# A change to a kernel

A Trainium2 kernel in raw Bass. Each change is traced through the code before it is run; then its result is given, and at the end why.

## The inputs

From the reference program:

~~~python
D_MODEL = 1024
BATCH = 1
SEQ = 512
DEPTH = 1
HEAD_DIM = 64
N_FOX_HEADS = 8
N_SB_HEADS = 8
FOX_WIDTH = N_FOX_HEADS * HEAD_DIM
SB_WIDTH = N_SB_HEADS * HEAD_DIM
N_GROUPS = 4
EXPERTS_PER_GROUP = 4
N_EXPERTS = N_GROUPS * EXPERTS_PER_GROUP
TOP_K_EXPERTS = 2
D_FF_EXPERT = D_MODEL // 2
Q_BLOCK = 128
RMS_EPS = 1e-6
N_MOD = 6
IN_SPLITS = (
    FOX_WIDTH, 2 * FOX_WIDTH, 3 * FOX_WIDTH,
    3 * FOX_WIDTH + N_FOX_HEADS,
    3 * FOX_WIDTH + N_FOX_HEADS + SB_WIDTH,
    3 * FOX_WIDTH + N_FOX_HEADS + 2 * SB_WIDTH,
    3 * FOX_WIDTH + N_FOX_HEADS + 3 * SB_WIDTH,
    3 * FOX_WIDTH + N_FOX_HEADS + 3 * SB_WIDTH + D_MODEL,
)
N_IN = 3 * FOX_WIDTH + N_FOX_HEADS + 3 * SB_WIDTH + 2 * D_MODEL
DEPTH_2 = 2
N_A_LAYERS = (DEPTH_2 + 1) // 2
N_C_LAYERS = DEPTH_2 // 2
D_FF = 4 * D_MODEL
EPS = 1e-6
NEG = -1e30
CONV_WIDTH = D_MODEL // 2
CONV_GROUPS = 8
CONV_K = 3
MLA_HEADS = 8
MLA_NOPE = 64
MLA_ROPE = 32
MLA_V = 64
MLA_KV_RANK = 256
ROPE_THETA = 10000.0
def setup_inputs(seed=0):
    out = dict(first_inputs(seed))
    for name, value in second_inputs(seed + 1).items():
        if name != "x":
            out[name + "_2"] = value
    return out
def setup_inputs(seed=0):
    import zlib
    import numpy as np
    out = dict(_drawn_inputs(seed))
    spreads = {}
    factors = {'norm1_g': 5.952,
     'b_forget': 6.237,
     'norm2_g': 3.916,
     'router_group_b': 7.004,
     'router_expert_b': 8.0,
     'a_q_norm_2': 8.0,
     'a_kv_norm_2': 5.044,
     'c_cmp_pe_k_2': 8.0}
    for name, (base, spread) in spreads.items():
        noise = np.random.default_rng([zlib.crc32(name.encode()), seed]).standard_normal(out[name].shape)
        drawn = base * np.exp(spread * noise) if base else spread * noise
        out[name] = jnp.asarray(drawn.astype(out[name].dtype))
    for name, factor in factors.items():
        out[name] = (out[name] * factor).astype(out[name].dtype)
    return out
~~~

## The kernel

This version passes the check below. Parts that the changes do not touch are left out, as marked.

~~~python
import numpy as np
import concourse.bass as bass
from concourse import mybir
F32 = mybir.dt.float32
F32R = mybir.dt.float32r
BF16 = mybir.dt.bfloat16
I32 = mybir.dt.int32
ALU = mybir.AluOpType
ACT = mybir.ActivationFunctionType
AX = mybir.AxisListType
P = 128
D = 1024
T = 512
NT = T // P
ND = D // P
W = 512
# ... lines 17 to 20 left out
MASKED = -1.0e30
FAR = 1.0e33
DH = 64
# ... lines 24 to 30 left out
NSA_H, NSA_G, NSA_R = 16, 4, 4
CMP_LEN, CMP_STRIDE = 32, 16
# ... lines 33 to 36 left out
VEC_AT = {}
# ... lines 38 to 68 left out
def constants():
    f = np.float32
    p = np.arange(P)[:, None]
    j = np.arange(T)[None, :] - (T - P)
    ident = np.eye(P, dtype=f)
    caus = np.where(j <= p, 0.0, MASKED).astype(f)
    strict = np.where(np.arange(P)[None, :] < p, 0.0, MASKED).astype(f)
    tok = np.arange(T).reshape(NT, P).T.astype(f)
    end = np.arange(NCMP + 1) * CMP_STRIDE + CMP_LEN - 1
    end[NCMP] = T
    centre = (np.arange(NCMP + 1) * CMP_STRIDE + (CMP_LEN - 1) / 2.0).astype(f)
    centre[NCMP] = 0.0
    cmp_row = np.where(end[None, None, :] <= tok[:, :, None], 0.0, MASKED).astype(f)
    cmp_col = np.where(end[:, None] <= np.arange(T)[None, :], 0.0, MASKED).astype(f)
    has = np.tile((np.arange(T) >= end[0]).astype(f), (NSA_H, 1))
    key_rows = np.zeros((6, 2 * T + P), f)
    key_rows[0:3] = np.concatenate([np.arange(T), np.arange(T), np.tile(centre, NSA_G)]).astype(f)
    key_rows[3, 0:T], key_rows[4, T:2 * T], key_rows[5, 2 * T:] = 1.0, 1.0, 1.0
    later_keys = np.where(np.arange(P)[:, None] <= np.arange(P)[None, :], 0.0, MASKED).astype(f)
    inv = (f(10000.0) ** (-np.arange(16, dtype=f) / f(16))).astype(f)
    ang = tok[:, :, None].astype(f) * inv[None, None, :]
    slopes = (2.0 ** (-8.0 * np.arange(1, NSA_H + 1) / NSA_H)).astype(f)
    slope_parts, rest = [], slopes.astype(np.float64)
    for _ in range(3):
        high = (rest.astype(f).view(np.uint32) & np.uint32(0xFFFF0000)).view(f)
# ... lines 94 to 104 stand in the diff
        sel[h, h, :] = 1.0
    first = np.tile(-np.arange(PER_GROUP, dtype=f) + PER_GROUP, (P, 1))
    base = np.tile(np.arange(EXPERTS, dtype=f) * P, (P, 1))
    spare = np.tile(np.arange(8, dtype=f)[:, None], (1, EXPERTS)).reshape(1, 8 * EXPERTS)
    return {
        "k_ident": ident, "k_caus": caus, "k_strict": strict,
        "k_cmp_row": cmp_row.reshape(P, P), "k_cmp_col": cmp_col, "k_has": has, "k_key_rows": key_rows,
        "k_later_keys": later_keys, "k_slopes": np.stack(slope_parts),
        "k_slope_cols": np.tile(np.stack(slope_parts, 1).reshape(-1), (P, 1)).astype(f), "k_pick": pick.reshape(P, 6 * P),
        "k_cos": np.cos(ang).astype(f).reshape(P, NT * 16), "k_sin": np.sin(ang).astype(f).reshape(P, NT * 16),
        "k_tri": tri, "k_ones": np.ones((P, T), f),
        "k_sel": sel.reshape(NH1, NH1 * P), "k_first": first, "k_base": base, "k_spare": spare,
    }
def program(nc, a, out):
    def sb(name, shape, dt=F32):
        return nc.alloc_sbuf_tensor(name, shape, dt)
    def sem(name):
        return nc.alloc_semaphore(name)
    X = sb("X", [P, NT, D])
    ht_at = nc.sbuf_base
    HT = sb("HT", [P, ND, T])
    HTH = nc.alloc_sbuf_tensor_at("HTH", [P, ND, T], F32R, offset=ht_at)
    htl_at = nc.sbuf_base
    HTL = sb("HTL", [P, ND, T], F32R)
    wh_at = nc.sbuf_base
    WH = sb("WH", [P, 2, 2, W], F32R)
    wl_at = nc.sbuf_base
    WL = sb("WL", [P, 2, 2, W], F32R)
    KCH = sb("KCH", [P, 4, NCMP + 1], F32R)
    KCL = sb("KCL", [P, 4, NCMP + 1], F32R)
    RING = sb("RING", [P, SLOTS, KK, W])
# ... lines 136 to 159 left out
    PB = [nc.alloc_psum_tensor(f"PB{i}", [P, T], F32) for i in range(8)]
    def big(at, *shape):
        n = int(np.prod(shape))
# ... lines 163 to 216 left out
    pv, normed, recip = sem("pv_done"), sem("normed"), sem("recip_ready")
    sb_beta, sb_scan = sem("sb_sigmoids_ready"), sem("sb_products_ready")
    o_tp, o_ht = sem("O_transposed"), sem("OT_written")
    r_lt = sem("route_logits_copied")
    r_mm, r_exp_in, r_exp, r_oh, r_rank, routed = (sem(f"route_{x}") for x in
                                                   ("logits", "exp_in", "exp", "onehot", "rank", "done"))
    zeroed, zero_out, sent = sem("zero_tile"), sem("dispatch_cleared"), sem("rows_dispatched")
    x_tp, x_ht, gu_done, silu_done, act_done, a_tp, a_ht, down_done, y_ev = (
        sem(f"moe_{x}") for x in ("rows_transposed", "rows_T", "gate_up", "silu", "act",
                                  "act_transposed", "act_T", "down", "y_copied"))
    half_merged = sem("half_merged")
    xs_in, y_out = [sem(f"moe_rows_in{m}") for m in range(2)], [sem(f"moe_y_stored{m}") for m in range(2)]
    spare_in, gathered = sem("spare_weights_in"), [sem(f"y_gathered{i}") for i in range(NT)]
    l_sq, l_sum, l_ms, l_rms, l_c, conv_in = (sem(f"latent_{x}") for x in
                                              ("squares", "sums", "ms", "rms", "normed", "conv_input"))
    m_qn, m_kn, m_tp, m_ht = sem("q_roped"), sem("k_roped"), sem("mla_transposed"), sem("mla_T")
    c_mm, c_dve, c_act = (sem(f"cmp_{x}") for x in ("products", "vector", "scalar"))
    pair_high, sums_in = sem("pair_high"), sem("forget_sums_ready")
    zero_done, consts_cast = sem("pads_written"), sem("constants_cast")
    swg_high, swg_low, gates_sig, gates_has, g_in = (sem(f"gate_{x}") for x in ("high", "low", "sigmoid", "masked", "rows_in"))
# ... lines 237 to 242 stand in the diff
    ci_ready, c_bc, c_used = (sem(f"sums_{x}") for x in ("weights", "spread", "used"))
    stored = sem("output_stored")
    ADAB, MODR = BIG[0:1, 0:6 * D], BIG[0:1, 6 * D:12 * D]
    VROWS, MROWS = BIG[0:NVEC, 12 * D:12 * D + P], BIG[0:48, 12 * D + P:12 * D + 2 * P]
    TMPB = BIG[:, 12 * D + 2 * P:12 * D + 3 * P]
    BF = sb("BF", [NH1, 1])
    QA, KA, QB, KB = (big(2048 * i, 4, T) for i in range(4))
    VA, VB, GB = big(8192, NT, 512), big(10240, NT, 512), big(12288, NH1, T)
    OT, MT, SIG = big(0, ND, T), big(4096, ND, T), big(8192, 8, T)
    GBS = NAT[:, :, T:D]
    FY, FA, FN, FG = (NAT[0:NH1, i, 0:T] for i in range(4))
    EXACT = ([SCORE[:, d, :] for d in range(4)] + [QS[:, d, :] for d in range(2)]
             + [PT[:, d, :, :].rearrange("p a b -> p (a b)") for d in range(2)])
    XS = [HT[:, 2 * i:2 * i + 2, :].rearrange("p a b -> p (a b)") for i in range(2)]
    XST = [HT[:, 4 + 2 * i:6 + 2 * i, :].rearrange("p a (b c) -> p (a b) c", b=4) for i in range(2)]
    SG = [NAT[:, 0, i * DFF:(i + 1) * DFF] for i in range(2)]
    ACTT = [NAT[:, 1, i * DFF:(i + 1) * DFF].rearrange("p (a b) -> p a b", a=4) for i in range(2)]
    YN = [NAT[:, 2 + i, :] for i in range(2)]
    SPW = big(0, 6, KK, W)
# ... lines 262 to 279 left out
    def small(*shape, parts=P):
        n = int(np.prod(shape))
# ... lines 282 to 300 left out
    SL3 = sb("SL3", [P, NSA_H])
    F = 4
    def over(name, start, shape, dt=F32):
        return nc.alloc_sbuf_tensor_at(name, shape, dt, offset=start)
    Q2 = over("Q2", big_at, [P, ND, T])
    NKA = over("NKA", big_at + 4096 * F, [P, 2 * NSA_G, T], F32R)
    NKB = over("NKB", big_at + 8192 * F, [P, 2 * NSA_G, T], F32R)
    NVA = over("NVA", big_at + 12288 * F, [P, 2 * NT * NSA_G * P + DH])
    key_c, later_c, row_c, col_c, pick_c, has_c = (8192, 9344, 9472, 9600, 10112, 10880)
    KEYC = over("KEYC", big_at + key_c * F, [P, 2 * T + P])
    LATERC = over("LATERC", big_at + later_c * F, [P, P])
    ROWC = over("ROWC", big_at + row_c * F, [P, NT, CMP_LEN])
    COLC = over("COLC", big_at + col_c * F, [CMP_LEN, T])
    PICKC = over("PICKC", big_at + pick_c * F, [P, 2, 3, P])
    HASC = over("HASC", big_at + has_c * F, [48, T])
    CWS = over("CWS", nat_at + 64 * F, [P, 2, CMP_LEN // 2, DH])
    small_at = [nat_at + 2112 * F]
    def tiny(name, shape, dt=F32):
        at_ = small_at[0]
        small_at[0] += -(-int(np.prod(shape[1:])) * F // 32) * 32
        assert small_at[0] <= nat_at + 4096 * F
        return over(name, at_, shape, dt)
    PER, CW2 = tiny("PER", [CMP_LEN, 2, DH]), tiny("CW2", [DH, 2, DH])
    PET, BC, HD = tiny("PET", [P, 2, CMP_LEN // 2]), tiny("BC", [DH, 2]), tiny("HD", [DH, 2, NSA_G, NCMP])
    VCA, PICK = tiny("VCA", [CMP_LEN, NSA_G * P + DH]), tiny("PICK", [P, 2, 3, P], F32R)
    SLP = tiny("SLP", [P, NSA_H, 3])
    ZS = [over("ZSK", score_at, [P, NSA_G, T]), over("ZSV", pt_at, [P, NSA_G, T])]
    SWGH = over("SWGH", score_at, [P, ND, 48], F32R)
    SWGL = over("SWGL", score_at + 384 * F, [P, ND, 48], F32R)
    PROB = over("PROB", score_at, [P, 4, T])
    OUP = [over("OUP0", pt_at, [P, 3, T]), over("OUP1", nat_at + 64 * F, [P, 3, T])]
# ... lines 332 to 338 stand in the diff
    KCA, KCB = KCH, KCL
    H1 = big(0, FF // P, T)
    def rows_at(p):
        return 32 * (p % 4) + 6 * (p // 4)
    NSA_BLOCKS = [(h, b, j) for h in range(NSA_H) for b in range(3) for j in range(1 if b == 2 else NT)]
    MAX_TURNS = [(b, m) for b in range(2) for m in range(3)] + [(2, 0)]
    MAX_PARTS = [(3,), (2, 0), (1,)]
    MAX_ORDER = ([(h, *t) for h in range(2) for t in MAX_TURNS[0:6]] + [(h, 2, 0) for h in range(2)]
                 + [(h, *t) for h in range(2, NSA_H) for t in MAX_TURNS])
    MAX_NO = {t: n for n, t in enumerate(MAX_ORDER)}
    PER_HEAD = len(NSA_BLOCKS) // NSA_H
    block = nc.Block()
    with block as blk:
        @blk.sync
        def _(sp):
            def load(n, src, kk=KK, width=W, turn=0, per_turn=0):
                if n >= SLOTS:
                    sp.wait_ge(chunk_begun, n - SLOTS + 2 + turn * per_turn)
                sp.dma_start(slot(n, kk, width), src).then_inc(arrived[n % SLOTS], 16)
            def halves(n, w, c0, k0=0, turn=0, per_turn=0):
# ... lines 359 to 432 left out
            for h in range(NSA_H):
                at_, src = rows_at(h // 2) + 3 * (h % 2), DH if h % 2 == 0 else 0
                for b in range(3):
                    sp.wait_ge(o_free, 3 * h + b + 1)
                    sp.dma_start(SUMS[at_ + b:at_ + b + 1, :], RST[src:src + 1, b, :]).then_inc(rs_in[h % 2], 16)
# ... lines 438 to 466 left out
        def keys(i, kind, b):
# ... lines 468 to 471 left out
        def move_probs(eng, copy, kind, n0, it, U, u, i, b):
# ... lines 473 to 475 left out
            rows = m[0][1]
            src = PB[4 + u % 2][0:rows, 0:len(m) * P]
            copy(PT[0:rows, u % 2, 0:len(m), :], src.rearrange("p (a b) -> p a b", b=P)).then_inc(ev[u % 2], 1)
# ... lines 479 to 499 left out
        def _(act):
            chain = [0]
            def link(ins):
                ins.then_inc(act_chain, 1)
                chain[0] += 1
                act.wait_ge(act_chain, chain[0])
# ... lines 506 to 509 left out
            def later(dst, src):
                act.dma_start(dst, src).then_inc(aux_in, 16)
# ... lines 512 to 515 left out
            for name, rows in VECS:
# ... lines 517 to 519 left out
                first(VROWS[VEC_AT[name]:VEC_AT[name] + rows, :], src.rearrange("a (r p) -> (a r) p", p=P))
# ... lines 521 to 581 left out
            def pair_highs(kind, it, p):
# ... lines 583 to 586 left out
                for m, src in enumerate((q, k)):
                    at_ = bass.ds(it * 2 + p, 1)
                    ins = nc.scalar.copy(PAIR_H[p][:, m, :], src[:, at_, :].rearrange("p a b -> p (a b)"))
# ... lines 590 to 593 left out
            def attention(kind):
# ... lines 595 to 597 left out
                with act.Fori(0, turns) as it:
                    n0 = AHEAD + u0 + it * U
                    for s in range(U + lag):
                        if kind in ("fox", "sb") and s in (0, NT):
                            pair_highs(kind, it, s // NT)
                        if s < U:
                            u, h, i, b = us[s]
                            nk, sc = keys(i, kind, b), SCORE[:, u % 4, :]
# ... lines 606 to 666 left out
            later(RBIAS[:, 0:4], row_on_all(a["router_group_b"][0]))
            later(RBIAS[:, 4:20], row_on_all(a["router_expert_b"][0]))
            later(FIRSTK, a["k_first"])
            later(BASE, a["k_base"])
            later(TRI, a["k_tri"])
            later(SPK, a["k_spare"])
# ... lines 673 to 731 left out
            later(CAUS, a["k_caus"])
# ... lines 733 to 766 left out
                        dst = H1[:, bass.ds(it * 16 + 4 * m, 4), :]
                        nc.scalar.activation(dst, dst, ACT.Square)
                    upto(16)
                meet(act, "act")
                upto = splitter(split, f"down{layer}", chunk_list(f"down{layer}", 16))
                upto(18)
                evac(GR[f"down{layer}"], lambda b: MN[:, b, 0:W])
                upto(32)
                projection_in(GR[f"down{layer}"])
                stats(MN, KVN)
            mlp(0)
            stats(X, fresh=True)
            v = VEC_AT["norm_mix_pre_2"] + 8
            gain_row(row_on_all(a["norm_mix_post_2"][1]))
            affine(COLS[:, v:v + 8], None)
            act.wait_ge(n_tp, tps[0])
            for m, x in enumerate("kv"):
                src = a[f"c_cmp_w1_{x}_2"][0].rearrange("(l two) d e -> two d l e", two=2)
                later(CWS[0:DH, m], src[0])
                later(CWS[DH:P, m], src[1])
                later(PER[:, m, :], a[f"c_cmp_pe_{x}_2"][0])
                later(CW2[:, m, :], a[f"c_cmp_w2_{x}_2"][0])
            later(KEYC[64:70, :], a["k_key_rows"])
            later(SL3[64:67, :], a["k_slopes"])
            later(SLP[:, :, :], a["k_slope_cols"].rearrange("p (h x) -> p h x", h=NSA_H))
            later(LATERC[:, :], a["k_later_keys"])
            later(ROWC[:, :, :], a["k_cmp_row"].rearrange("p (i n) -> p i n", i=NT))
            later(COLC[:, :], a["k_cmp_col"])
            later(PICKC[:, :, :, :], a["k_pick"].rearrange("p (s b n) -> p s b n", s=2, b=3))
            later(HASC[32:48, :], a["k_has"])
            g = GR["cin"]
            upto = splitter(split, "cin", chunk_list("cin", 10))
            upto(6)
            evac(g, lambda b: Q2[:, b, :], scale=DH ** -0.5)
            act.wait_ge(norm_low, NORM_LOW["cin"])
            nc.scalar.copy(SWGH[:, :, 0:32], SW[:, :, SW_GT + NSA_H:SW_GT + 48])
            nc.scalar.copy(SWGH[:, :, 32:48], SW[:, :, SW_GT:SW_GT + NSA_H]).then_inc(swg_high, 1)
            upto(9)
            act.wait_ge(acc_done, g + 3)
            nc.scalar.activation(GS_[:, :], PB[0][0:48, :], ACT.Sigmoid).then_inc(gates_sig, 1)
            act.wait_ge(gates_sig, 1)
            act.sem_inc(acc_free[0], 1)
            upto(14)
            act.wait_ge(acc_done, g + 4)
            for j in range(2):
                ps = PB[4 + j]
                nc.scalar.copy(ZS[0][0:DH, 2 * j, :], ps[0:DH, :])
# ... lines 814 to 817 left out
            def keys_high(b, bank):
# ... lines 819 to 822 left out
                for j in range(2):
                    ps, even, odd = PB[bank + j], b * NSA_G + 2 * j, b * NSA_G + 2 * j + 1
                    nc.scalar.copy(NKA[0:DH, even, :], ps[0:DH, :])
                    nc.scalar.copy(NKB[0:DH, even, :], ps[0:DH, :])
                    nc.scalar.copy(NKB[DH:P, odd, :], ps[DH:P, :])
                    nc.scalar.copy(NKA[0:DH, odd, :], ps[DH:P, :])
                    nc.scalar.copy(NKB[0:DH, odd, :], ps[DH:P, :]).then_inc(k_high, 1)
# ... lines 830 to 834 left out
            for m in range(2):
                act.wait_ge(c_mm, 2 + m)
                nc.scalar.activation(HD[:, m, :, :].rearrange("p a b -> p (a b)"), PB[m][0:DH, 0:NSA_G * NCMP],
                                     ACT.Gelu_apprx_tanh, bias=BC[:, m:m + 1]).then_inc(c_act, 1)
            for h in range(NSA_H):
                act.dma_start(G[rows_at(h // 2) + 3 * (h % 2):rows_at(h // 2) + 3 * (h % 2) + 3, :],
                              GS_[h:48:NSA_H, :]).then_inc(g_in, 16)
            act.wait_ge(zero_done, 1)
            act.wait_ge(c_mm, 5)
            kc = PB[5][0:DH, 0:NSA_G * NCMP].rearrange("p (g n) -> p g n", g=NSA_G)
            nc.scalar.copy(KCA[0:DH, :, 0:NCMP], kc)
            nc.scalar.copy(KCB[0:DH, :, 0:NCMP], kc).then_inc(kc_high, 1)
            def max_row(h):
                act.wait_ge(mt_done, h + 1)
                nc.scalar.copy(NQA[64:70, h % 4, :], PB[7][64:70, :]).then_inc(mrow_ready, 1)
            def move_out(h, b):
                u, half, row = 3 * h + b, slice(h % 2 * DH, h % 2 * DH + DH), DH if h % 2 == 0 else 0
# ... lines 852 to 861 left out
            for n in range(len(NSA_BLOCKS) + 2):
                if n < len(NSA_BLOCKS):
                    h, b, j = NSA_BLOCKS[n]
                    rows, width = (CMP_LEN, T) if b == 2 else (P, T - j * P)
# ... lines 866 to 868 left out
                    nc.scalar.activation(PROB[0:rows, n % 4, 0:width], PB[n % 3][0:rows, 0:width], ACT.Exp).then_inc(p_done, 1)
# ... lines 870 to 873 left out
                if n < len(NSA_BLOCKS) and n % PER_HEAD == PER_HEAD - 1 and n // PER_HEAD + 2 < NSA_H:
# ... lines 875 to 882 left out
        def _(pool):
            chain = [0]
            def link(ins):
                ins.then_inc(pool_chain, 1)
                chain[0] += 1
                pool.wait_ge(pool_chain, chain[0])
# ... lines 889 to 891 left out
            def low_parts():
                for d in range(ND):
                    pool.wait_ge(norm_high[d % 2], highs[0] + d // 2 + 1)
                    nc.gpsimd.tensor_tensor(HTL[:, d, :], EXACT[d], HTH[:, d, :].bitcast(F32), ALU.subtract).then_inc(norm_low, 1)
# ... lines 896 to 918 left out
            def pair_lows(kind, before, q, k):
                with pool.Fori(0, ATT[kind][1]) as it:
                    for p in range(2):
                        wait_apart(pool, pair_high, before + it * 2 + p + 1)
                        for m, src in enumerate((q, k)):
                            ins = nc.gpsimd.tensor_tensor(PAIR_L[p][:, m, :], one(src, it * 2 + p),
                                                          PAIR_H[p][:, m, :].bitcast(F32), ALU.subtract)
# ... lines 926 to 976 left out
            pool.wait_ge(acc_free[1], (GR["kvup"] + 1) // 2 + 1)
            pool.wait_ge(m_kn, 1)
            for i in range(NT):
                kv = KVN[:, i, :].rearrange("p (h d) -> p h d", h=MLA_H)
                nc.gpsimd.tensor_copy(KN[:, i, :, 0:NOPE], kv[:, :, 0:NOPE])
                nc.gpsimd.tensor_copy(KN[:, i, :, NOPE:QK_D],
                                      KR2[:, i, :].unsqueeze(1).broadcast_to([P, MLA_H, ROPE_D])).then_inc(m_kn, 1)
            meet(pool, "pool")
            def mla_copy(it):
                return [(QS[0:QK_D, :, :], QM[0:QK_D, bass.ds(it * 2, 2), :])]
            copy_heads("mla", mla_copy)
            meet(pool, "pool")
            def mlp():
                low_parts()
                meet(pool, "pool")
            mlp()
            low_parts()
            nc.gpsimd.memset(VCA[:, :], 1.0)
            nc.gpsimd.memset(KCA[:, :, :].bitcast(F32), 0.0)
            nc.gpsimd.memset(KCB[:, :, :].bitcast(F32), 0.0)
# ... lines 997 to 1002 stand in the diff
            link(nc.gpsimd.tensor_copy(KCA[64:70, :, :].rearrange("p a b -> p (a b)"), KEYC[64:70, 2 * T:2 * T + P]))
            nc.gpsimd.tensor_copy(LKB[:, :], LATERC[:, :])
            nc.gpsimd.tensor_copy(CMB4[:, :, :].rearrange("p i (g n) -> p i g n", g=NSA_G),
                                  ROWC[:, :, :].unsqueeze(2).broadcast_to([P, NT, NSA_G, CMP_LEN]))
            link(nc.gpsimd.tensor_copy(CMT[:, :], COLC[:, :]))
            nc.gpsimd.tensor_copy(PICK[:, :, :, :], PICKC[:, :, :, :]).then_inc(consts_cast, 1)
            g = GR["cin"]
            pool.wait_ge(acc_done, g + 6)
            pool.wait_ge(acc_free[0], g // 2 + 2)
            pool.wait_ge(acc_free[1], g // 2 + 2)
            nc.gpsimd.tensor_copy(MX[:, :, :, 0:3], SLP[:, :, :].unsqueeze(2).broadcast_to([P, NSA_H, NT, 3])).then_inc(mx_set, 1)
            pool.wait_ge(mx_set, 1)
            for h in range(NSA_H):
# ... lines 1016 to 1021 stand in the diff
                nc.gpsimd.tensor_copy(NQB[DH:P, h % 4, :], src).then_inc(q_high, 1)
                pool.wait_ge(q_high, h + 1)
                high = NQA[0:DH, h % 4, :] if h % 2 == 0 else NQB[DH:P, h % 4, :]
                nc.gpsimd.tensor_tensor(NQB[0:DH, h % 4, :], src, high.bitcast(F32), ALU.subtract).then_inc(q_ready, 1)
                pool.wait_ge(q_ready, h + 1)
            meet(pool, "pool")
            mlp()
        @blk.tensor
        def _(pe):
            def begin(ins, n):
                ins.then_inc(chunk_begun, 1)
            def await_chunk(n, turn=0, per_turn=0):
                pe.wait_ge(arrived[n % SLOTS], slot_count(n, turn, per_turn))
            def await_set(g, turn=0, per_turn=0):
                pe.wait_ge(acc_free[g % 2], g // 2 + turn * (per_turn // 2))
            def group(g, c, kind, src, chunks=2, turn=0, groups_a_turn=0, chunks_a_turn=0, k_base=0,
                      k_total=None, opens=True, closes=True):
                if opens:
                    await_set(g, turn, groups_a_turn)
                for m in range(chunks):
                    await_chunk(c + m, turn, chunks_a_turn)
# ... lines 1043 to 1064 left out
            def split_group(g, stage, q0, kind, parts=4, turn=0, groups_a_turn=0, parts_a_turn=0, wait_norm=None):
                await_set(g, turn, groups_a_turn)
                for m in range(parts):
                    q = q0 + m
                    pe.wait_ge(low_ready, part_no(stage, q, turn, parts_a_turn) + 1)
                    w = (WH[:, q % 2], WL[:, q % 2])
                    for b in range(4):
                        for k in range(2):
# ... lines 1073 to 1075 left out
                            for n, ins in enumerate(three(PB[4 * (g % 2) + b][:, :], w, k, (HTH, HTL), kk, kind,
                                                          slice(b * P, (b + 1) * P), m == 0 and k == 0,
# ... lines 1078 to 1106 left out
            rows = [0]
            def rows_to_T():
                for d in range(ND):
                    for i in range(NT):
                        if d == 0:
                            pe.wait_ge(n_xn, rows[0] * NT + i + 1)
                        ins = pe.transpose(PB[d][:, i * P:(i + 1) * P], NAT[:, i, d * P:(d + 1) * P], IDENT[:, :])
                    ins.then_inc(n_tp, 1)
                rows[0] += 1
            def attention(kind, products, v, before_head):
# ... lines 1117 to 1119 left out
                with pe.Fori(0, turns) as it:
                    n0 = AHEAD + u0 + it * U
                    for s in range(U + lag + 1):
                        if s < U:
                            u, h, i, b = us[s]
                            nk = keys(i, kind, b)
# ... lines 1126 to 1172 left out
            for h in range(NH1):
                pe.matmul(PB[h][:, :], IDENT[0:NH1, h:h + 1].broadcast_to([NH1, P]), FG, start=True, stop=True).then_inc(fg_mm, 1)
            meet(pe, "pe")
            def pair_products(it, h, i, b, nk):
                r, p = slice((h % 2) * DH, (h % 2 + 1) * DH), h // 2
# ... lines 1178 to 1370 left out
            for m in range(3, 5):
                await_set(g + m + 1)
                bank = 4 * ((g + m + 1) % 2)
                for n in range(4):
# ... lines 1375 to 1378 left out
                    for b in range(2 + NT):
                        for k in range(2):
                            kk, ends = 2 * n + k, (n == 0 and k == 0, n == 3 and k == 1)
                            if b < 2:
                                mms = three(PB[bank + b][:, :], w, k, (HTH, HTL), kk, "T", slice(b * P, (b + 1) * P), *ends)
                            else:
                                i = b - 2
                                ends = (ends[0] and i % 2 == 0, ends[1] and i % 2 == 1)
                                mms = three(PB[bank + 2 + i // 2][:, (i % 2) * 256:(i % 2) * 256 + 256], wv, k, (HTH, HTL),
                                            kk, "N", slice(i * P, (i + 1) * P), *ends)
# ... lines 1389 to 1397 left out
                ins = pe.transpose(PB[2][0:DH, m * CMP_LEN:(m + 1) * CMP_LEN], PER[:, m, :], IDENT[0:CMP_LEN, 0:CMP_LEN])
            ins.then_inc(c_mm, 1)
            for m in range(2):
                pe.wait_ge(zk_moved if m == 0 else zv_moved, 1)
                for l in range(CMP_LEN // 2):
                    z = ZS[m][:, :, 2 * l:2 * l + CMP_STRIDE * (NCMP - 1) + 1:CMP_STRIDE]
                    dst = PB[m][0:DH, 0:NSA_G * NCMP].rearrange("p (a b) -> p a b", a=NSA_G)
                    ins = pe.matmul(dst, CWS[:, m, l, :], z, start=(l == 0), stop=(l == CMP_LEN // 2 - 1))
                ins.then_inc(c_mm, 1)
            pe.wait_ge(c_dve, 1)
            for m in range(2):
                for l in range(CMP_LEN // 2):
                    ins = pe.matmul(PB[3][0:DH, m:m + 1], CWS[:, m, l, :], PET[:, m, l:l + 1], start=(l == 0),
                                    stop=(l == CMP_LEN // 2 - 1))
            ins.then_inc(c_mm, 1)
            def maxima(h, b, turn):
                n = MAX_NO[h, b, turn]
                bank, grp = PB[3 + n % 2], h // NSA_R
                if n >= 2:
                    pe.wait_ge(m_max, n - 1)
# ... lines 1418 to 1431 stand in the diff
                pe.wait_ge(m_max, MAX_NO[h, 2, 0] + 1)
                if h == 0:
                    pe.wait_ge(mx_set, 1)
                if h > 0:
                    pe.wait_ge(mrow_ready, h)
                if h >= 5:
                    pe.wait_ge(c_used, 3 * ((h - 3) // 2))
                for i in range(NT):
                    ins = pe.matmul(PB[7][64:70, i * P:(i + 1) * P], MX[:, h, i, :], IDENT[:, :], start=True, stop=True)
                ins.then_inc(mt_done, 1)
            def spread(p, b):
# ... lines 1443 to 1451 stand in the diff
                    pe.wait_ge(p_done, n - 2)
                if b == 0 and j == 0:
                    pe.wait_ge(mrow_ready, h + 1)
# ... lines 1455 to 1465 stand in the diff
                else:
                    ins = pe.matmul(dst[:, 0:P], IDB[:, :], LKB[:, :], start=False, stop=True)
                ins.then_inc(s_done, 1)
            def weighted(n):
                h, b, j = NSA_BLOCKS[n]
                u, grp = 3 * h + b, h // NSA_R
                pe.wait_ge(p_done, n + 1)
                if j == 0 and u >= 2:
                    pe.wait_ge(o_free, u - 1)
                if j == 0 and u == 0:
                    pe.wait_ge(cmp_ready, 1)
                at_ = grp * P + (DH if h % 2 == 0 else 0)
                if b == 2:
                    lhs, rhs, dst = VCA[:, at_:at_ + P], PROB[0:CMP_LEN, n % 4, :], PB[5 + u % 2][:, :]
                else:
                    at_ += (b * NT + j) * NSA_G * P
                    lhs, rhs, dst = NVA[:, at_:at_ + P], PROB[:, n % 4, 0:T - j * P], PB[5 + u % 2][:, j * P:T]
                last = b == 2 or j == NT - 1
                ins = pe.matmul(dst, lhs, rhs, start=(j == 0), stop=last)
                ins.then_inc(pv_blk, 1)
# ... lines 1486 to 1496 left out
            pe.matmul(PB[5][0:DH, 0:NSA_G * NCMP], CW2[:, 0, :], HD[:, 0, :, :].rearrange("p a b -> p (a b)"),
                      start=True, stop=True).then_inc(c_mm, 1)
            for q in range(NSA_G):
# ... lines 1500 to 1506 left out
            for n in range(len(NSA_BLOCKS) + 2):
                h, t = n // PER_HEAD, n % PER_HEAD
                if n < len(NSA_BLOCKS):
                    scores(n)
                    if h + 2 < NSA_H and t < len(MAX_TURNS):
# ... lines 1512 to 1516 left out
                    if h + 2 < NSA_H and t == PER_HEAD - 1:
# ... lines 1518 to 1520 left out
            for b in range(3):
                spread(NSA_H // 2 - 1, b)
# ... lines 1523 to 1527 left out
        def _(dve):
            chain = [0]
            def link(ins):
                ins.then_inc(dve_chain, 1)
                chain[0] += 1
                dve.wait_ge(dve_chain, chain[0])
# ... lines 1534 to 1543 left out
            with dve.Fori(0, 3) as it:
                for g in range(4):
                    dve.wait_ge(acc_done, GR["mod"] + g + 1 + it * 4)
                    at_ = bass.ds(it * (4 * W) + g * W, W)
                    V.tensor_tensor(MODR[:, at_], PB[4 * (g % 2)][0:1, :], ADAB[:, at_], ALU.add).then_inc(acc_free[g % 2], 1)
# ... lines 1549 to 1567 left out
            def split(stage, q, n, turn, parts_a_turn, chunks_a_turn):
                dve.wait_ge(high_ready, part_no(stage, q, turn, parts_a_turn) + 1)
                ins = V.tensor_tensor(WL[:, q % 2], halves_of(n, q), WH[:, q % 2].bitcast(F32), ALU.subtract)
                if stage in INPUTS:
                    rows = slice(2 * (q % 2), 2 * (q % 2) + 2)
                    ins = V.tensor_tensor(HTL[:, rows, :], INPUTS[stage](q), HTH[:, rows, :].bitcast(F32), ALU.subtract)
# ... lines 1574 to 1595 left out
            def attention(kind, bias, dst):
# ... lines 1597 to 1599 left out
                with dve.Fori(0, turns) as it:
                    n0 = AHEAD + u0 + it * U
                    per_unit = 2 if kind == "nsa" else 1
                    for s in range(U + lag + 1):
# ... lines 1604 to 1609 left out
                        if s < U:
                            u, h, i, b = us[s]
                            nk, sc, ps = keys(i, kind, b), SCORE[:, u % 4, :], PB[u % 4]
# ... lines 1613 to 1628 left out
                        if kind == "nsa" and lag <= s < U + lag:
                            u, h, i, b = us[s - lag]
                            dve.wait_ge(recip, done + 1)
                            gate = GATE[:, i, bass.ds(it * NSA_R + (b * NSA_H + h), 1)]
# ... lines 1633 to 1667 left out
            V.tensor_tensor(FWL, SW[:, :, SW_FA:SW_FA + NH1], FWH.bitcast(F32), ALU.subtract).then_inc(fw_low, 1)
# ... lines 1669 to 1712 left out
            for half in range(2):
# ... lines 1714 to 1716 left out
                at_ = slice(half * W, (half + 1) * W)
                for b in range(NT):
                    ins = V.tensor_tensor(SCORE[:, b, :], PB[4 * half + b][:, :], ROW[:, at_], ALU.mult)
                ins.then_inc(acc_free[half], 1)
                dve.wait_ge(acc_free[half], g // 2 + 1)
                for b in range(NT):
                    link(V.tensor_tensor(X[:, b, at_], X[:, b, at_], SCORE[:, b, :], ALU.add))
# ... lines 1724 to 1729 left out
            link(V.tensor_tensor(RL, PB[3][:, 0:NT * 32].rearrange("p (a b) -> p a b", a=NT)[:, :, 0:20],
                                 RBIAS.unsqueeze(1).broadcast_to([P, NT, 20]), ALU.add))
            def on4(v):
                return v.unsqueeze(2).broadcast_to([P, NT, 4])
            def pick(vals, diff, key, top, onehot):
                link(V.tensor_reduce(top[:, :, 0], vals, AX.X, ALU.max))
                link(V.tensor_tensor(diff, vals, on4(top[:, :, 0]), ALU.subtract))
                link(V.tensor_scalar(key, diff, 0.0, None, ALU.is_equal))
                link(V.tensor_tensor(key, key, FIRSTK.unsqueeze(1).broadcast_to([P, NT, 4]), ALU.mult))
# ... lines 1739 to 1741 left out
            pick(RL[:, :, 0:4], GD, KEY, TOP, OHG)
            prod = RP.rearrange("p t (g j) -> p t g j", g=GROUPS)
            link(V.tensor_tensor(prod, RL[:, :, 4:20].rearrange("p t (g j) -> p t g j", g=GROUPS),
                                 OHG.unsqueeze(3).broadcast_to([P, NT, GROUPS, PER_GROUP]), ALU.mult))
            link(V.tensor_reduce(ES, prod.rearrange("p t g j -> p t j g"), AX.X, ALU.add))
            pick(ES, D2, KEY, TOP, OH1)
            link(V.scalar_tensor_tensor(out=ES2, in0=OH1, scalar=MASKED, in1=ES, op0=ALU.mult, op1=ALU.add))
            pick(ES2, D2, KEY, TOP2, OH2)
            V.tensor_tensor(D2[:, :, 0], TOP2[:, :, 0], TOP[:, :, 0], ALU.subtract).then_inc(r_exp_in, 1)
            for m, oh in ((0, OH1), (1, OH2)):
                link(V.tensor_tensor(OH[:, m].rearrange("p t (g j) -> p t g j", g=GROUPS),
                                     OHG.unsqueeze(3).broadcast_to([P, NT, GROUPS, PER_GROUP]),
                                     oh.unsqueeze(2).broadcast_to([P, NT, GROUPS, PER_GROUP]), ALU.mult))
# ... lines 1755 to 1773 left out
            link(V.tensor_tensor(sh, cs, te, ALU.subtract))
            link(V.tensor_scalar(sh, sh, float(P), float(EXPERTS * P - P), ALU.mult, ALU.add))
            link(V.tensor_tensor(sh, sh, BASE, ALU.subtract))
            on_tiles = lambda v: v.unsqueeze(1).broadcast_to([P, NT, EXPERTS])
# ... lines 1778 to 1786 left out
            link(V.tensor_tensor(spk, spk, CS[0:1, 0, :].unsqueeze(1).broadcast_to([1, 8, EXPERTS]), ALU.is_ge))
# ... lines 1788 to 1847 left out
            for m, (v, name, tiles) in enumerate(((CQ, "a_q_norm_2", 6), (CKV, "a_kv_norm_2", 2))):
                dve.wait_ge(l_rms, m + 1)
                link(V.reciprocal(RT[:, m, :], RT[:, m, :]))
                for k in range(tiles):
                    at_ = VEC_AT[name] + k
                    ins = V.scalar_tensor_tensor(out=v[:, k, :], in0=v[:, k, :], scalar=COLS[:, at_:at_ + 1], in1=RT[:, m, :],
                                                 op0=ALU.mult, op1=ALU.mult)
            ins.then_inc(l_c, 1)
            def rope(v, heads, out_):
                shape = [P, NT, heads, 16] if heads else [P, NT, 16]
                wide = (lambda t: t[:, :, :].unsqueeze(2).broadcast_to(shape)) if heads else (lambda t: t[:, :, :])
# ... lines 1859 to 1867 left out
                link(V.tensor_tensor(tmp[0], tmp[0], tmp[1], ALU.subtract))
# ... lines 1869 to 1939 left out
            V.tensor_tensor(SWGL[:, :, 0:32], SW[:, :, SW_GT + NSA_H:SW_GT + 48], SWGH[:, :, 0:32].bitcast(F32), ALU.subtract)
            V.tensor_tensor(SWGL[:, :, 32:48], SW[:, :, SW_GT:SW_GT + NSA_H], SWGH[:, :, 32:48].bitcast(F32),
                            ALU.subtract).then_inc(swg_low, 1)
# ... lines 1943 to 1959 left out
            def values_and_low(b, bank):
                dve.wait_ge(acc_done, g + 5 + b)
                dve.wait_ge(zero_done, 1)
                to = NVA[:, b * NT * NSA_G * P:(b + 1) * NT * NSA_G * P].rearrange("p (j g n) -> p j g n", j=NT, g=NSA_G)
                for j in range(2):
                    V.tensor_copy(to[:, 2 * j:2 * j + 2, :, DH:P],
                                  PB[bank + 2 + j][:, :].rearrange("p (j g d) -> p j g d", j=2, g=NSA_G))
                for j in range(2):
                    ps, even, odd = PB[bank + j], b * NSA_G + 2 * j, b * NSA_G + 2 * j + 1
                    dve.wait_ge(k_high, 2 * b + j + 1)
                    V.tensor_tensor(NKB[DH:P, even, :], ps[0:DH, :], NKA[0:DH, even, :].bitcast(F32), ALU.subtract)
                    ins = V.tensor_tensor(NKB[DH:P, odd, :], ps[DH:P, :], NKB[DH:P, odd, :].bitcast(F32), ALU.subtract)
                ins.then_inc(acc_free[bank // 4], 1)
            upto(18)
            values_and_low(0, 0)
            upto(20)
            values_and_low(1, 4)
            dve.wait_ge(c_mm, 1)
            for half in range(2):
                ins = V.tensor_copy(PET[half * DH:(half + 1) * DH, :, :],
# ... lines 1980 to 1985 stand in the diff
                n = MAX_NO[h, b, turn]
                dve.wait_ge(m_done, n + 1)
                bank = PB[3 + n % 2]
                if b == 2:
                    own = bank[:, :].rearrange("p (i g n) -> p i g n", i=NT, g=NSA_G)[:, :, h // NSA_R, :]
                    ins = V.tensor_reduce(MX[:, h, :, 5], own, AX.X, ALU.max, negate=True)
                else:
                    for i in MAX_PARTS[turn]:
                        at_ = 384 if (turn, i) == (1, 0) else 0
                        ins = V.tensor_reduce(MX[:, h, i, 3 + b:4 + b], bank[:, at_:at_ + (i + 1) * P], AX.X, ALU.max, negate=True)
                ins.then_inc(m_max, 1)
            def weights(p):
                rows = slice(32 * (p % 4), 32 * (p % 4) + 12)
                for par in range(2):
                    dve.wait_ge(rs_in[par], 48 * (p + 1))
# ... lines 2001 to 2008 stand in the diff
                if b == 0:
                    V.tensor_tensor(dst, PB[7][:, :], o, ALU.mult).then_inc(c_used, 1)
                    return
                V.tensor_tensor(TMP[:, :], PB[7][:, :], o, ALU.mult).then_inc(c_used, 1)
                dve.wait_ge(c_used, 3 * p + b + 1)
                link(V.tensor_tensor(dst, dst, TMP[:, :], ALU.add))
            for h in range(2):
                for b, turn in MAX_TURNS[0:6]:
                    reduce_max(h, b, turn)
            dve.wait_ge(kc_high, 1)
            V.tensor_tensor(KCB[DH:P, :, 0:NCMP], PB[5][0:DH, 0:NSA_G * NCMP].rearrange("p (g n) -> p g n", g=NSA_G),
                            KCA[0:DH, :, 0:NCMP].bitcast(F32), ALU.subtract)
            dve.wait_ge(c_mm, 6)
            V.tensor_copy(VCA[0:NCMP, 0:NSA_G * P].rearrange("p (g n) -> p g n", g=NSA_G)[:, :, DH:P],
                          PB[6][0:NCMP, 0:NSA_G * DH].rearrange("p (g d) -> p g d", g=NSA_G)).then_inc(cmp_ready, 1)
            for h in range(2):
                reduce_max(h, 2, 0)
            for h in range(NSA_H):
                for t in range(PER_HEAD):
                    if h + 2 < NSA_H and t < len(MAX_TURNS):
# ... lines 2029 to 2033 left out
            weights(NSA_H // 2 - 1)
            for b in range(3):
                gather_out(NSA_H // 2 - 1, b)
# ... lines 2037 to 2054 left out
def kernel(**inputs):
# ... lines 2056 to 2059 left out
    given = {name: np.ascontiguousarray(inputs[name]) for name in _INS}
# ... lines 2061 to 2068 left out
~~~

## The check

Each version is built for the chip and then run in the instruction-level simulator with its race detector on. The run must end, and the outputs must be finite and agree with the reference within bounds. A version can fail by a data race, a semaphore race, a deadlock, NaN or inf, wrong values, a read of memory that it has not written, or a refusal by the build. The simulator fills memory that was never written with NaN and refuses most reads of bytes that still belong to an earlier tile. The race detector takes semaphore waits and drains, with what follows from them, as order. Queue order serves between TensorE's matmuls and transposes, except in the row-tile case below; on another engine it does not order a compute instruction's write after an earlier compute instruction's read, whatever the distance. It also counts as data races, when nothing orders them, two engines on one PSUM bank and 32-partition quadrant, reads included; two matmuls from different row tiles of one tiling mode into one bank and quadrant; and two Pool instructions in which different Q7 cores both read or both write the same 16 partitions, the cores being counted from each operand's start partition. A wait on an engine's compute instruction covers its earlier compute instructions. Most reads of SBUF or PSUM bytes last written under another tensor's name are refused, padding included.

## Change 1, to the kernel above

~~~diff
--- before.py
+++ after.py
@@ -94,11 +94,11 @@
         slope_parts.append(high)
         rest = rest - high
     pick = np.zeros((P, 2, 3, P), f)
-    for q in range(4):
+    for low in (0, DH):
         for s in range(2):
             for b in range(3):
-                pick[32 * q + 6 * s + b, s, b, 0:DH] = 1.0
-                pick[32 * q + 6 * s + 3 + b, s, b, DH:P] = 1.0
+                pick[low + 6 * s + b, s, b, 0:DH] = 1.0
+                pick[low + 6 * s + 3 + b, s, b, DH:P] = 1.0
     tri = (np.arange(P)[None, :] > p).astype(f)
     sel = np.zeros((NH1, NH1, P), f)
     for h in range(NH1):
@@ -237,6 +237,7 @@
     zk_moved, zv_moved, k_high = sem("zk_moved"), sem("zv_moved"), sem("keys_high")
     kc_high, cmp_ready = sem("cmp_keys_high"), sem("cmp_ready")
     q_high, q_slope, q_ready = sem("q_high"), sem("q_slope_rows"), sem("q_ready")
+    pad_rows, wt_clear = sem("pad_rows_cleared"), sem("weight_rows_cleared")
     m_done, m_max, mt_done, mrow_ready, mx_set = (sem(f"max_{x}") for x in ("products", "reduced", "transposed", "rows", "slopes"))
     s_done, p_done, pv_blk, o_done, o_free = (sem(f"nsa_{x}") for x in ("scores", "probs", "block_used", "out", "out_moved"))
     rs_in = [sem("sums_even_in"), sem("sums_odd_in")]
@@ -332,7 +333,7 @@
     TMP, CI = over("TMP", pt_at + 1536 * F, [P, T]), over("CI", nat_at + 1600 * F, [P, T])
     NQA, NQB = over("NQA", ht_at, [P, 4, T], F32R), over("NQB", htl_at, [P, 4, T], F32R)
     OTS = [over("OTA", ht_at + 2048 * F, [P, 4, T]), over("OTB", htl_at + 2048 * F, [P, 4, T])]
-    WTH, WTL = over("WTH", wh_at, [P, T], F32R), over("WTL", wh_at + 512 * F, [P, T], F32R)
+    WT, CIH = over("WT", wh_at, [P, 2, T], F32R), over("CIH", wh_at + 1408 * F, [P, T], F32R)
     MX = over("MX", wh_at + 1024 * F, [P, NSA_H, NT, 6])
     RST, SUMS = over("RST", wl_at, [P, 3, T]), over("SUMS", wl_at + 1536 * F, [P, T])
     GS_, G = over("GSIG", ones_at, [48, T]), over("G", sw_at, [P, T])
@@ -997,6 +998,8 @@
             nc.gpsimd.memset(NVA[:, :], 1.0).then_inc(zero_done, 1)
             pool.wait_ge(zero_done, 1)
             pool.wait_ge(aux_in, AUX["nsa"])
+            nc.gpsimd.memset(NKA[64:P, :, :].bitcast(F32), 0.0).then_inc(pad_rows, 1)
+            pool.wait_ge(pad_rows, 1)
             for b in range(2):
                 nc.gpsimd.tensor_copy(NKA[64:70, b * NSA_G:(b + 1) * NSA_G, :],
                                       KEYC[64:70, b * T:(b + 1) * T].unsqueeze(1).broadcast_to([6, NSA_G, T]))
@@ -1016,6 +1019,9 @@
                 if h >= 4:
                     pool.wait_ge(s_done, PER_HEAD * (h - 3))
                 src = Q2[h % 2 * DH:h % 2 * DH + DH, h // 2, :]
+                if h < 4:
+                    nc.gpsimd.memset(NQA[64:P, h, :].bitcast(F32), 0.0).then_inc(pad_rows, 1)
+                    pool.wait_ge(pad_rows, h + 2)
                 link(nc.gpsimd.tensor_copy(NQA[0:DH, h % 4, :], src))
                 nc.gpsimd.tensor_copy(NQA[64:67, h % 4, :], SL3[64:67, h:h + 1].broadcast_to([3, T])).then_inc(q_slope, 1)
                 pool.wait_ge(q_slope, h + 1)
@@ -1418,14 +1424,14 @@
                 if b == 2:
                     for i in range(NT):
                         dst = bank[:, i * P:(i + 1) * P]
-                        pe.matmul(dst, NQA[0:67, h % 4, i * P:(i + 1) * P],
-                                  KCA[0:67, :, :].rearrange("p a b -> p (a b)"), start=True, stop=False)
+                        pe.matmul(dst, NQA[:, h % 4, i * P:(i + 1) * P],
+                                  KCA[:, :, :].rearrange("p a b -> p (a b)"), start=True, stop=False)
                         ins = pe.matmul(dst, IDB[:, :], CMB4[:, i, :], start=False, stop=True)
                 else:
                     for i in MAX_PARTS[turn]:
                         at_ = 384 if (turn, i) == (1, 0) else 0
-                        pe.matmul(bank[:, at_:at_ + (i + 1) * P], NQA[0:67, h % 4, i * P:(i + 1) * P],
-                                  NKA[0:67, b * NSA_G + grp, 0:(i + 1) * P], start=True, stop=False)
+                        pe.matmul(bank[:, at_:at_ + (i + 1) * P], NQA[:, h % 4, i * P:(i + 1) * P],
+                                  NKA[:, b * NSA_G + grp, 0:(i + 1) * P], start=True, stop=False)
                         ins = pe.matmul(bank[:, at_ + i * P:at_ + (i + 1) * P], IDB[:, :], CMB[:, :], start=False, stop=True)
                 ins.then_inc(m_done, 1)
             def max_T(h):
@@ -1443,9 +1449,7 @@
                 pe.wait_ge(ci_ready, p + 1)
                 pe.wait_ge(c_used, 3 * p + b)
                 pe.wait_ge(mrow_ready, min(2 * p + 5, NSA_H))
-                rows = slice(32 * (p % 4), 32 * (p % 4) + 12)
-                pe.matmul(PB[7][:, :], PICK[rows, p // 4, b, :], WTH[rows, :], start=True, stop=False)
-                pe.matmul(PB[7][:, :], PICK[rows, p // 4, b, :], WTL[rows, :], start=False, stop=True).then_inc(c_bc, 1)
+                pe.matmul(PB[7][:, :], PICK[:, p // 4, b, :], WT[:, p % 2, :], start=True, stop=True).then_inc(c_bc, 1)
             def scores(n):
                 h, b, j = NSA_BLOCKS[n]
                 if n >= 3:
@@ -1455,11 +1459,11 @@
                 grp = h // NSA_R
                 if b == 2:
                     dst, q0 = PB[n % 3][0:CMP_LEN, :], 0
-                    keys = KCA[0:70, grp, :], KCB[:, grp, :]
+                    keys = KCA[:, grp, :], KCB[:, grp, :]
                 else:
                     dst, q0 = PB[n % 3][:, 0:T - j * P], j * P
-                    keys = NKA[0:70, b * NSA_G + grp, q0:q0 + P], NKB[:, b * NSA_G + grp, q0:q0 + P]
-                pe.matmul(dst, keys[0], NQA[0:70, h % 4, q0:T], start=True, stop=False)
+                    keys = NKA[:, b * NSA_G + grp, q0:q0 + P], NKB[:, b * NSA_G + grp, q0:q0 + P]
+                pe.matmul(dst, keys[0], NQA[:, h % 4, q0:T], start=True, stop=False)
                 pe.matmul(dst, keys[1], NQB[:, h % 4, q0:T], start=False, stop=False)
                 if b == 2:
                     ins = pe.matmul(dst, IDB[0:CMP_LEN, 0:CMP_LEN], CMT[:, :], start=False, stop=True)
@@ -1980,6 +1984,7 @@
                                     PB[2][0:DH, 0:2 * CMP_LEN].rearrange("p (m l two) -> p m l two", m=2, two=2)[:, :, :, half])
             ins.then_inc(c_dve, 1)
             V.memset(SUMS[:, :], 1.0)
+            link(V.memset(WT[:, :, :].bitcast(F32), 0.0))
             dve.wait_ge(c_mm, 4)
             V.tensor_copy(BC[:, :], PB[3][0:DH, 0:2]).then_inc(c_dve, 1)
             def reduce_max(h, b, turn):
@@ -2001,8 +2006,9 @@
                 dve.wait_ge(g_in, 16 * NSA_H)
                 link(V.reciprocal(CI[rows, :], SUMS[rows, :]))
                 link(V.tensor_tensor(CI[rows, :], CI[rows, :], G[rows, :], ALU.mult))
-                link(V.tensor_copy(WTH[rows, :], CI[rows, :]))
-                V.tensor_tensor(WTL[rows, :], CI[rows, :], WTH[rows, :].bitcast(F32), ALU.subtract).then_inc(ci_ready, 1)
+                V.tensor_copy(WT[0:12, p % 2, :], CI[rows, :])
+                link(V.tensor_copy(CIH[rows, :], CI[rows, :]))
+                V.tensor_tensor(WT[DH:DH + 12, p % 2, :], CI[rows, :], CIH[rows, :].bitcast(F32), ALU.subtract).then_inc(ci_ready, 1)
             def gather_out(p, b):
                 dve.wait_ge(c_bc, 3 * p + b + 1)
                 dst, o = OTS[p // 4][:, p % 4, :], OUP[p % 2][:, b, :]
~~~

### Trace

1. The hunks in order.
 - `constants`: `pick` rows move from 32q+… to 0+… and 64+….
 - New semaphores `pad_rows` and `wt_clear`.
 - `WTH`/`WTL` become `WT` [P,2,T] at wh_at, with `CIH` at wh_at+1408F.
 - Pool: a memset of `NKA[64:P]`, counted on `pad_rows`.
 - Pool head loop: a memset of `NQA[64:P, h]` for h<4.
 - `maxima`: the contraction goes from rows 0:67 to all 128 of NQA, NKA and KCA.
 - `spread`: one 128-row matmul replaces two 12-row ones, into PB[7].
 - `scores`: rows 0:70 become all 128.
 - DVE: a memset of `WT`.
 - `weights`: writes `WT[0:12]`, `CIH[rows]` and `WT[64:76]`.

2. Space under wh_at. WH is 2·2·512 = 2048 floats. WT takes 0..1024. MX takes 1024 plus 16·4·6 = 384, ending at 1408. CIH runs from 1408 to 1920. Nothing overlaps and all of it fits in WH. The `wt_clear` semaphore has no printed use, which is harmless.

3. Can the WT memset hit WH while matmuls still read it? DVE passes `dve.wait_ge(c_mm, 1)` first. That increment sits on a PE transpose issued after the projection groups, and a wait on an engine's compute instruction covers its earlier compute instructions. The memset is linked, so it is complete before any `weights`.

4. `weights(p)` and `spread(p)`, with rows = 32(p%4)..+12. For p=0, CI[0:12] goes to WT[0:12, 0], and its low part goes to WT[64:76, 0]. PICK with s=0 has ones at rows b and 3+b, and at 64+b and 67+b, so both parts are summed. For p=5, rows are 32:44, the slot is 1 and s=1, so rows 6+b, 9+b, 70+b and 73+b are picked. That is `rows_at(5)` = 32+6, which matches. For p=7 rows are 96:108, slot 1, s=1. Rows 12..63 and 76..127 of WT hold the memset zeros, and PICK is filled from PICKC on all 128 partitions. The two inputs of the subtract, CI[rows] and CIH[rows], start on the same partition. CIH is written under its own name by the linked copy before it is read, and that link also covers the copy into `WT[0:12]`.

5. WT slot reuse: is spread(p-2) done before weights(p) writes? `gather_out(p-2, 2)` waits for c_bc at 3(p-2)+3. The calls for middle p are in left-out lines. Only the tail is printed: weights(7), then gather_out(7,b). The order in the middle is not established here.

6. NKA memset. It follows `pool.wait_ge(aux_in, AUX["nsa"])` and precedes the key copy into rows 64:70, with `pool.wait_ge(pad_rows, 1)` between them. KEYC and the other constants lie at big_at+8192F and above, outside NKA's 4096..8192. ScalarE's key copies write only NKA[0:64]. Rows 70..127 therefore stay zero. KCA was memset whole, so its rows 70..127 are zero as well.

7. NQA memset. h=0 reaches pad_rows=2 and waits for 2; h=3 reaches 5 and waits for 5. The counts agree. Rows 70..127 of each of the four slots are zeroed once and no printed line writes them again, so the padding in `scores` adds zero.

8. `maxima` now also contracts rows 67:70, which 0:67 left out. What do the two operands hold there? `key_rows[3, 0:T]`, `key_rows[4, T:2*T]` and `key_rows[5, 2*T:]` are 1.0. So NKA row 67 is ones for b=0, NKA row 68 is ones for b=1, and KCA row 69 is ones. The factor is therefore 1 in exactly the branch's own row.

9. The NQA side for h=0..3. Rows 67:70 are zero from the memset when maxima(h) runs. `max_row(h)` writes `NQA[64:70, h % 4, :]` only after mt_done, and `max_T(h)` waits for m_max through that head's last turn. These heads get the right maximum.

10. The NQA side for h=4, slot 0. Pool waits for s_done at PER_HEAD·1, so head 0's scores are finished. Those scores waited for `mrow_ready` at 1, so ScalarE's copy into NQA[64:70, 0] has landed. Pool then rewrites `NQA[0:DH]` and `NQA[64:67]`. The memset is under `if h < 4`, and nothing rewrites 67:70. Those rows still hold head 0's negated maxima, r0 = −m0. This is stale data, ordered and written, so it is neither a race nor an unwritten read.

11. Does the stale row cancel? maxima(4) yields m4 + r0 for each query and branch, and DVE stores MX = −(m4 + r0) = m0 − m4. `max_row(4)` puts that in row 67+b. The scores of head 4 then peak at m4 + m0 − m4 = m0 instead of 0. Softmax is invariant to a per-query shift, so only range matters.

12. Size of m0. The score adds slope × key position through rows 64:67, with no query-position term printed; `max_row` supplies the only subtraction. The head 0 slope is 2^(−0.5) = 0.707. At query 511 the diagonal key contributes about 361 before q·k. fp32 Exp overflows near 88, which position alone passes from about query 125. `nc.scalar.activation(PROB..., PB[n % 3]..., ACT.Exp)` takes such values for head 4 and writes +inf.

13. Downstream, `weighted` multiplies the infinite probabilities by signed values and by the ones columns. The row sum is inf, its reciprocal is 0, and the spread weight times an infinite output gives NaN. Heads 5, 6 and 7 repeat this with heads 1, 2 and 3, whose slopes are 0.5, 0.354 and 0.25.

14. Remaining legality. The 128-row F32R operands all start at partition 0, and PB[7] and PB[n%3] are still one bank each. The removed `rows` slicing carried no wait.

15. Weighing. The WT reuse in step 5 is only an unseen order. The stale maxima rows follow on every schedule, since s_done and mrow_ready force them, and the Exp of head 4 overflows. The first failure should be inf in PROB, followed by NaN in the output.

Verdict before the run: it produces NaN or inf (chance of passing: 4 in 100).

### Result

The version produced NaN or inf.

~~~text
NonfiniteError: dt.float32@PB0_set:[[512, 128], [1, 512]]_acted has 46542 nonfinite elements, 71.0174560546875%
~~~

## Trying a fix

Steps 10 to 12 find it. PB0 with 128 rows and 512 columns fits head 4's first block, n = 36. Its exponent is about 0.177·(key − query) + 0.707·query, which passes 88 from roughly query 145 on average, near the message's 71 percent.

~~~diff
--- before.py
+++ after.py
@@ -1020,7 +1020,6 @@
                     pool.wait_ge(s_done, PER_HEAD * (h - 3))
                 src = Q2[h % 2 * DH:h % 2 * DH + DH, h // 2, :]
-                if h < 4:
-                    nc.gpsimd.memset(NQA[64:P, h, :].bitcast(F32), 0.0).then_inc(pad_rows, 1)
-                    pool.wait_ge(pad_rows, h + 2)
+                nc.gpsimd.memset(NQA[64:P, h % 4, :].bitcast(F32), 0.0).then_inc(pad_rows, 1)
+                pool.wait_ge(pad_rows, h + 2)
                 link(nc.gpsimd.tensor_copy(NQA[0:DH, h % 4, :], src))
                 nc.gpsimd.tensor_copy(NQA[64:67, h % 4, :], SL3[64:67, h:h + 1].broadcast_to([3, T])).then_inc(q_slope, 1)
~~~

Every reused slot now has rows 67:70 zero before its maxima, and the contraction stays at 128 rows. Head h−4's scores waited for mrow_ready, and Pool waits for s_done, so the memset follows both the old write and reads. pad_rows ends at 17, as waited for. The WT slot reuse rests on left-out calls, and a race there could have been hidden; that is the main remaining risk. Chance of passing: 85 in 100.

The patched version passed the check.

The pass confirms that stale rows in reused slots were the fault and that the WT slot reuse raises no race in the simulator; the patched version was not run on a chip. It cures the fault and keeps the 128-row contraction. It gives up clearing each slot once: Pool now clears 64 rows and waits for every head. For `h >= 4`, clearing `NQA[64:70]` alone would reach all rows that ScalarE dirties.

## Why change 1 failed

The deciding rule is the code's arithmetic: a matmul adds every contracted row's product, and rows 67:70 meet ones on the key side, so they must be zero until `max_row` fills them. Before the change `NQA[0:67...]` left them out of `maxima`, so what the slot's last head left there did no harm. A chip would be harmed too, since the stale rows are ordered data; not run.

The trace in hindsight. The forecast was right, by the true cause. Step 10 decided it, with step 8's ones rows; steps 11 and 12 give the overflow, and the message fits them. Step 13's NaN through `weighted` and its repeats in heads 5 to 7 were not reached; the message stops at the activation's own result. Step 3's transpose order and step 5's reuse of WT lean on left-out lines. The patched version leaves WT as it is, and it passed, which settles that doubt for the simulator.

To carry over. When a matmul's contraction is widened over rows that another step fills later, check each reuse of a rotating slot, not only the first pass: a clear done once does not remove what the previous user left in the newly contracted rows.
